# A change to a kernel

A Trainium2 kernel in raw Bass. Each change is traced through the code before it is run; then its result is given, and at the end why.

## The inputs

From the reference program:

~~~python
D_MODEL = 1024
BATCH = 1
SEQ = 512
DEPTH = 2
DEC_BATCH = 8
DEC_SEQ = 16
PAST_LEN = 256
CHUNK = 64
N_EVEN = (DEPTH + 1) // 2
N_ODD = DEPTH // 2
RMS_EPS = 1e-6
LN_EPS = 1e-5
CONF_DIM = 512
CONF_WIDTH = 31
SSD_HEADS = 8
SSD_HEAD_DIM = 64
SSD_DIM = SSD_HEADS * SSD_HEAD_DIM
SSD_STATE = 128
SSD_GROUPS = 2
SSD_CONV = 4
SSD_XBC = SSD_DIM + 2 * SSD_GROUPS * SSD_STATE
SSD_CHUNK = CHUNK
EV_PROJ = 2 * CONF_DIM + SSD_DIM + SSD_XBC + SSD_HEADS
EV_MIX = CONF_DIM + SSD_DIM
SC_DIM = 512
SC_WIDTH = 3
FOX_HEADS = 8
FOX_HEAD_DIM = 64
FOX_DIM = FOX_HEADS * FOX_HEAD_DIM
Q_BLOCK = 128
OD_PROJ = 3 * SC_DIM + 3 * FOX_DIM + FOX_HEADS
OD_MIX = SC_DIM + FOX_DIM
MEM_TOKENS = 256
MEM_HEADS = 4
MEM_HEAD_DIM = 128
MEM_DIM = MEM_HEADS * MEM_HEAD_DIM
FFN_DIM = -(-8 * D_MODEL // (3 * 256)) * 256
kernel_name = 'hybrid_stream_encoder_step'
~~~

The reference program's inputs, by name, type and shape:

~~~text
x_prompt: float32 [1, 512, 1024]
x_sample: float32 [8, 16, 1024]
state_conf_conv: float32 [1, 8, 30, 512]
state_ssd_conv: float32 [1, 8, 3, 1024]
state_ssd: float32 [1, 8, 8, 64, 128]
state_sconv: float32 [1, 8, 2, 512]
cache_fox_k: float32 [1, 8, 256, 8, 64]
cache_fox_v: float32 [1, 8, 256, 8, 64]
cache_fox_logf: float32 [1, 8, 256, 8]
cache_mem_k: float32 [2, 8, 256, 4, 128]
cache_mem_v: float32 [2, 8, 256, 4, 128]
mem_prompt: float32 [1, 256, 1024]
norm_mix_g: float32 [2, 1024]
norm_cross_g: float32 [2, 1024]
norm_mem_g: float32 [2, 1024]
norm_ffn_g: float32 [2, 1024]
ev_w_in: float32 [1, 1024, 2568]
ev_w_out: float32 [1, 1024, 1024]
conf_dw_w: float32 [1, 31, 512]
conf_dw_b: float32 [1, 512]
conf_ln_g: float32 [1, 512]
conf_ln_b: float32 [1, 512]
ssd_conv_w: float32 [1, 4, 1024]
ssd_conv_b: float32 [1, 1024]
ssd_dt_bias: float32 [1, 8]
ssd_a_log: float32 [1, 8]
ssd_d: float32 [1, 8]
ssd_norm_g: float32 [1, 512]
od_w_in: float32 [1, 1024, 3080]
od_w_out: float32 [1, 1024, 1024]
sconv_w: float32 [1, 3, 512]
fox_q_norm_g: float32 [1, 64]
fox_k_norm_g: float32 [1, 64]
fox_f_bias: float32 [1, 8]
xa_wq: float32 [2, 1024, 512]
xa_wk: float32 [2, 1024, 512]
xa_wv: float32 [2, 1024, 512]
xa_wo: float32 [2, 512, 1024]
xa_q_norm_g: float32 [2, 128]
xa_k_norm_g: float32 [2, 128]
ffn_w1: float32 [2, 1024, 2816]
ffn_w3: float32 [2, 1024, 2816]
ffn_w2: float32 [2, 2816, 1024]
~~~

## The kernel

This version passes the check below. Parts that the changes do not touch are left out, as marked.

~~~python
from contextlib import ExitStack
import numpy as np
import concourse.bass as bass
from concourse import mybir
F32 = mybir.dt.float32
F32R = mybir.dt.float32r
ALU = mybir.AluOpType
ACT = mybir.ActivationFunctionType
AX_X = mybir.AxisListType.X
P = 128
D = 1024
KD = D // P
SEQ, REQ, STEP = 512, 8, 16
NS = REQ * STEP
T = SEQ + NS
PAST = 256
HID = 2816
KH = HID // P
HALF = KH // 2
KS = 6
CONF, CW = 512, 31
XBC, XW = 1024, 4
SC, SW = 512, 3
NH = 8
HD = 64
MH, MT = 4, 256
CPROMPT, CREQ = CW - 1 + SEQ, CW - 1 + STEP
CONF_ROW = CPROMPT + REQ * CREQ
XPROMPT, XREQ = XW - 1 + SEQ, XW - 1 + STEP
XBC_ROW = XPROMPT + REQ * XREQ
SPROMPT, SREQ = SW - 1 + SEQ, SW - 1 + STEP
SC_ROW = SPROMPT + REQ * SREQ
NCH = T // P
NSEG = SEQ // P + REQ
KALL = PAST + STEP
NEG = -1e30
RING = 4
WCH = 2048
LAYERS = 2
CONST = {}
def _place(table, name, n):
    table[name] = (table.get("_", 0), n)
    table["_"] = table.get("_", 0) + n
for _n, _w in (("ident", P), ("ones", P), ("half", P), ("cmask", P), ("lmask", P), ("smask", P),
               ("d8", NH), ("nd8", NH), ("sel", 4 * P), ("nd16", P), ("req", REQ), ("negwin", 240), ("r16", P), ("m16", STEP)):
    _place(CONST, _n, _w)
PAR = {}
for _n, _w in (("mix0", KD), ("mix1", KD), ("cross0", KD), ("cross1", KD), ("mem0", KD), ("mem1", KD),
               ("ffn0", KD), ("ffn1", KD), ("cw", 4 * CW), ("cb", 4), ("lng", 4), ("lnb", 4),
               ("xw", KD * XW), ("xb", KD), ("gn", 4), ("sw", 4 * SW), ("fq", 1), ("fk", 1),
               ("xq0", 1), ("xq1", 1), ("xk0", 1), ("xk1", 1), ("dskip", 4),
               ("dtb", 1), ("alog", 1), ("fb", 1), ("wdt", KD * NH), ("wf", KD * NH)):
    _place(PAR, _n, _w)
SCAN_TILES = 5 * (NCH - 1) + 4 + REQ
TILE = {}
for _n, _c in (("glu", 8), ("mk0", 4), ("mv0", 2), ("mk1", 4), ("mv1", 2), ("xbc", 8), ("dt", 1), ("z", 4),
               ("tok", 2), ("scan", SCAN_TILES), ("evout", 8),
# ... lines 58 to 72 left out
def summed(m):
    return m + 1 + (4 if m >= 24 else 0)
CHUNKS, CHUNK, PIECE0 = [], {}, {"_": 0}
def _chunks(name, count, width, ends):
    CHUNK[name] = len(CHUNKS)
    CHUNKS.extend(("w_" + name, i, width, ends(i)) for i in range(count))
def _pairs(tile):
    return lambda i: TILE0[tile] + 2 * i + 2
def _cross_ffn(l):
    _chunks("q" + l, 2, WCH, _pairs("q" + l))
    _chunks("wo" + l, 4, 4 * 256, _pairs("wo" + l))
    for half in "ab":
        for name in ("up" + l + half, "down" + l + half):
            PIECE0[name] = PIECE0["_"]
            count, width = (HALF, WCH) if name[0] == "u" else (KD, HALF * P)
            PIECE0["_"] += 2 * count
            _chunks(name, count, width, lambda i: -(PIECE0[name] + 2 * i + 2))
# ... lines 90 to 103 left out
FOX_ITEMS = [(h, qt) for h in range(NH) for qt in range(4)]
NFOX = 4 * NH + REQ
NX = 10
SCALE_X = 128 ** -0.5
def build(nc, dram):
    ctx = ExitStack()
    with ctx:
        def sb(name, shape):
            return ctx.enter_context(nc.sbuf_tensor(name, shape, F32))
        def sem(name):
            return ctx.enter_context(nc.semaphore(name))
        const = sb("const", [P, CONST["_"]])
        par = sb("par", [P, PAR["_"]])
        def cst(name, rows=P):
            o, n = CONST[name]
            return const[0:rows, o:o + n]
        def pr(name, i=0, rows=P):
            o = PAR[name][0] + i
            return par[0:rows, o:o + 1]
# ... lines 123 to 136 left out
        ARENA = 24064
        with nc.sbuf_tensor("h", [P, KD, T], F32) as h:
            with nc.sbuf_tensor("arena", [P, ARENA], F32) as arena:
                pass
        hs = ctx.enter_context(nc.sbuf_tensor("h_split", [P, 2, KD, T], F32R))
        gs = ctx.enter_context(nc.sbuf_tensor("g_split", [P, 2, HALF, T], F32R))
        ws = ctx.enter_context(nc.sbuf_tensor("w_split", [P, 2, 2, KD * P], F32R))
        assert 2 * KD * T + 2 * HALF * T + 4 * KD * P <= KD * T + ARENA
        class Region:
            def __init__(self, at=0):
                self.at = at
            def __call__(self, *shape, rows=P):
                n = int(np.prod(shape))
                v = arena[0:rows, self.at:self.at + n]
                self.at += n
                assert self.at <= ARENA, self.at
                names = "abcd"[:len(shape)]
                if len(shape) > 1:
                    v = v.rearrange(f"p ({' '.join(names)}) -> p {' '.join(names)}",
                                    **{c: s for c, s in zip(names[1:], shape[1:])})
                return v
        r = Region()
        aglu = r(4, CONF_ROW)
        xbcp = r(KD, XBC_ROW)
        scan_room = r.at
        zs = r(4, T)
        memx = arena[:, scan_room:scan_room + KD * MT].rearrange("p (k m) -> p k m", k=KD)
        acc = r(4, T)
        xbcc = r(KD, T)
        xbcc_at = r.at - KD * T
        memh = arena[:, xbcc_at:xbcc_at + LAYERS * KD * MT].rearrange("p (l k m) -> p l k m", l=LAYERS, k=KD)
        hT = r(512)
        xdt = r(512)
# ... lines 170 to 176 left out
        ysc = r(4, P)
        assert r.at <= scan_room
        r = Region(scan_room + 4 * T)
        Pm = r(NH, P)
        Ee = r(4, P)
        assert r.at <= xbcc_at
        r = Region()
        cgu = r(4, SC_ROW)
        cacc = r(4, T)
        fqk = r(8, T)
        fv = r(NCH, 512)
        kc = r(2, 4, PAST)
        vc = r(2, 2, 512)
        qblk = r(2, 640)
        flog = r(REQ, KALL, rows=NH)
        fcr = r(REQ, KALL, rows=NH)
        fcp = r(SEQ, rows=NH)
        fl = r(T, rows=NH)
        fqd = r(2, NH, STEP, rows=NH)
        r = Region()
        xq = r(4, T)
        xo = r(4, T)
        xkc = r(4, 2, MH, MT)
        xvc = r(4, 2, 2, 512)
        xqb = r(REQ, 320)
        wf = work[:, :, :].rearrange("p a b -> p (a b)")
        fP = wf[:, 0:3 * 512].rearrange("p (b m) -> p b m", b=3)
        xP = wf[:, 0:3 * 512].rearrange("p (b s m) -> p b s m", b=3, s=2)
        fPT = xPT = wf[:, 3 * 512:5 * 512].rearrange("p (b k m) -> p b k m", b=2, k=4)
        assert 5 * 512 <= 4 * T
        G = [ctx.enter_context(nc.psum_tensor(f"G{i}", [P, 1024], F32)) for i in range(2)]
        S = ctx.enter_context(nc.psum_tensor("S", [P, 2, 512], F32))
        Q = ctx.enter_context(nc.psum_tensor("Q", [P, 2, 512], F32))
        QF = Q[:, :, :].rearrange("p a b -> p (a b)")
        HT = T // 2
        GF = [G[i][:, 512 - HT:512 + HT] for i in range(2)]
        high, split = sem("high"), sem("split")
        half_used = sem("half_used")
        h_raw, h_hi = sem("h_raw"), sem("h_hi")
        const_in, x_in, mem_in, pads_in = sem("const_in"), sem("x_in"), sem("mem_in"), sem("pads_in")
        chunk_in = [sem(f"chunk_in{i}") for i in range(RING)]
        tile_done = sem("tile_done")
        read = [sem(f"read{i}") for i in range(2)]
        S_done, Q_done = sem("S_done"), sem("Q_done")
        S_read = [sem(f"S_read{i}") for i in range(2)]
        Q_read = [sem(f"Q_read{i}") for i in range(2)]
        act_self, dve_self = sem("act_self"), sem("dve_self")
        sq_ready, sq_used = sem("sq_ready"), sem("sq_used")
        stat_read, rstd_ready = sem("stat_read"), sem("rstd_ready")
        applied = sem("applied")
        mk_applied, pool_self = sem("mk_applied"), sem("pool_self")
        small_ready, outs = sem("small_ready"), sem("outs")
        conv, xconv, xbc_done = sem("conv"), sem("xconv"), sem("xbc_done")
        mixed = sem("mixed")
        dt_abs, dt_log, cs_ready, de_ready = map(sem, ("dt_abs", "dt_log", "cs_ready", "de_ready"))
        state_in, xdte_ready, gated, hT_zero = map(sem, ("state_in", "xdte_ready", "gated", "hT_zero"))
        neg_ready, prob_ready, qblk_ready = map(sem, ("neg_ready", "prob_ready", "qblk_ready"))
        keys_in = [sem(f"keys_in{i}") for i in range(2)]
        values_in = [sem(f"values_in{i}") for i in range(2)]
        xcache_in = [sem(f"xcache_in{i}") for i in range(4)]
        sc_in, flog_in, f_abs, f_log, f_ready, fcum_ready, gbc = map(
            sem, ("sc_in", "flog_in", "f_abs", "f_log", "f_ready", "fcum_ready", "gbc"))
        block = ctx.enter_context(nc.Block())
        CONV_OUTS = 8 + 16
        SCAN_OUTS = CONV_OUTS + 2 + 2
        ODD_OUTS = SCAN_OUTS + 8 + 3
        def tile_wait(eng, n):
            eng.wait_ge(tile_done, n + 1)
        def read_wait(eng, n):
            eng.wait_ge(read[n % 2], n // 2 + 1)
        def padded(buf, j, pad, prompt, req, off):
            a = buf[:, j, off:off + SEQ]
            b = buf[:, j, prompt:prompt + REQ * req].rearrange("p (r t) -> p r t", r=REQ)
            return a, b[:, :, off:off + STEP]
        def raw_tile(k):
            return (tmp, sq)[k // 2 % 2][:, k % 2, :]
        def piece(name, u, s):
            up = name[0] == "u"
            w = ring[:, (CHUNK[name] + u) % RING, 0:WCH if up else HALF * P]\
                .rearrange("p (k n) -> p k n", k=KD if up else HALF)
            src = w[:, :, s * P:(s + 1) * P] if up else w[:, s * KS:HALF if s else KS]
            KT = src.shape[1]
            parts = [ws[:, s, part, 0:KT * P].rearrange("p (k n) -> p k n", k=KT) for part in range(2)]
            return src, parts[0], parts[1]
        def runs(ap):
            return ap.rearrange("p (r t) -> p r t", r=REQ)
        @block.sync
        def _(sp):
# ... lines 265 to 267 left out
            def load(c, idx, free):
                array, _, width, _ = CHUNKS[c]
                if free is not None:
                    done, count = free
                    sp.wait_ge(done, count)
                sp.dma_start(ring[:, c % RING, 0:width], dram[array][idx].rearrange("a p n -> (a p) n"))\
                    .then_inc(chunk_in[c % RING], 16)
            def slot_free(c):
                if c < RING:
                    return None
                count = CHUNKS[c - RING][3]
                return (tile_done, count) if count > 0 else (split, -count)
            c = 0
            while c < len(CHUNKS):
                name, idx = CHUNKS[c][0][2:], CHUNKS[c][1]
                if name in PIECE0:
                    count = HALF if name[0] == "u" else KD
                    for u in range(RING):
                        load(c + u, slice(u, u + 1), slot_free(c + u))
# ... lines 287 to 300 left out
            def store(dst, src):
                pool.dma_start(dst, src).then_inc(outs, 16)
                stores[0] += 1
            def stores_landed():
                pool.wait_ge(outs, 16 * stores[0])
# ... lines 306 to 346 left out
            def cross_caches(l, after):
                tile_wait(pool, after)
                for n in range(4):
                    pool.dma_start(xkc[:, n], dram["mem_k"][l, n]).then_inc(xcache_in[n], 16)
                    pool.dma_start(xvc[:, n], dram["mem_v"][l, n]).then_inc(xcache_in[n], 16)
# ... lines 352 to 357 left out
            def fox_keys(rq):
                if rq >= 2:
                    pool.wait_ge(S_done, 2 * NCH + NX + 4 * NH + rq - 1)
                pool.dma_start(kc[:, rq % 2], dram["fox_k"][rq]).then_inc(keys_in[rq % 2], 16)
            def fox_values(rq):
                if rq >= 2:
                    tile_wait(pool, TILE0["fo"] + 4 * NH + rq - 2)
                pool.dma_start(vc[:, rq % 2], dram["fox_v"][rq]).then_inc(values_in[rq % 2], 16)
# ... lines 366 to 395 left out
        def _(pe):
            nsq, nready, nstat = [0], [0], [0]
            nS, nQ = [0, 0], [0, 0]
            def mm(out, lhsT, rhs, start, stop, **kw):
                return nc.tensor.matmul(out, lhsT, rhs, start=start, stop=stop, **kw)
            def chunk(c):
                pe.wait_ge(chunk_in[c % RING], 16 * (c // RING + 1))
                return c % RING
            def begin(n, before=None):
                pe.wait_ge(read[n % 2], n // 2 if before is None else before)
                return G[n % 2]
            def project(n, wslot, col, KT, rhs, cols=256, width=T, normed=None):
                out = begin(n)
                wide = min(512, width)
                for k in range(KT):
                    if normed is not None:
                        pe.wait_ge(applied, normed + k)
                    w = ring[:, wslot, k * cols + col:k * cols + col + P]
                    first, last = k == 0, k == KT - 1
                    m = mm(out[:, 0:wide], w, rhs(k)[:, 0:wide], first, last)
                    if width > 512:
                        m = mm(out[:, 512:width], w, rhs(k)[:, 512:width], first, last)
                m.then_inc(tile_done, 1)
            def split_product(n, slot, p, KT, rhs, before=None, normed=None, start=0, stop=True):
                if start == 0:
                    begin(n, before)
                out = GF[n % 2]
                pe.wait_ge(split, p + 1)
                for k in range(KT):
                    if normed is not None:
                        pe.wait_ge(applied, normed + k)
                    for wpart, xpart in ((0, 0), (0, 1), (1, 0)):
                        w = ws[:, slot, wpart, k * P:(k + 1) * P]
                        for f in range(2):
                            fr = slice(f * HT, (f + 1) * HT)
                            m = mm(out[:, fr], w, rhs[:, xpart, start + k, fr],
                                   k == 0 and start == 0 and wpart + xpart == 0,
                                   stop and k == KT - 1 and wpart == 1)
                m.then_inc(tile_done if stop else half_used, 1)
            def rows(buf):
                return lambda k: buf[:, k, :]
# ... lines 437 to 451 left out
            def fill_S(b):
                pe.wait_ge(S_read[b], nS[b])
                nS[b] += 1
            def fill_Q(b):
                pe.wait_ge(Q_read[b], nQ[b])
                nQ[b] += 1
            pe.wait_ge(const_in, 32)
            ones, ident = cst("ones"), cst("ident")
            def projections(name, tiles, KT, rhs, cols=256, after=None, norm=None):
                normed = APPLIED[norm] - KD + 1 if norm else None
                for n in range(tiles):
                    if n % 2 == 0:
                        s = chunk(CHUNK[name] + n // 2)
                    project(TILE0[name] + n, s, n % 2 * P, KT, rhs, cols=cols, normed=None if n else normed)
                    if after:
                        after(n)
            def lagged_stat(n):
                if n:
                    stat(n - 1, KD, ones)
            def narrow(name, wname):
                out = begin(TILE0[name])
                o = PAR[wname][0]
                for k in range(KD):
                    w = par[:, o + k * NH:o + (k + 1) * NH]
                    mm(out[0:NH, 0:512], w, h[:, k, 0:512], k == 0, k == KD - 1)
                    m = mm(out[0:NH, 512:T], w, h[:, k, 512:T], k == 0, k == KD - 1)
                m.then_inc(tile_done, 1)
            def frame_major(n, lhs, sa, sc):
                out = begin(n)
                for k in range(KD):
                    mm(out[:, 0:256], lhs(k), ring[:, sa, k * 256:(k + 1) * 256], k == 0, k == KD - 1,
                       skip_group_check=True)
                    m = mm(out[:, 256:512], lhs(k), ring[:, sc, k * 256:(k + 1) * 256], False, k == KD - 1,
                           skip_group_check=True)
                m.then_inc(tile_done, 1)
# ... lines 487 to 594 left out
            def cross_and_ffn(l):
                stat(KD - 1, KD, ones)
                projections(f"q{l}", 4, KD, rows(h), norm=f"cross{l}", after=lambda n: n and stat(0, 1, ones))
                stat(0, 1, ones)
                pe.wait_ge(applied, APPLIED[f"q{l}.3"])
                pe.wait_ge(stat_read, nstat[0])
                def scores(it):
# ... lines 602 to 605 left out
                    for sl in range(2):
                        o = S[:, b, sl * MT:(sl + 1) * MT]
                        if it < 8:
                            qt, hh = it // 2, 2 * (it % 2) + sl
                            m = mm(o, xq[:, hh, qt * P:(qt + 1) * P], mkT[:, l, hh, :], True, True)
                            continue
                        pair = 2 * (it - 8) + sl
# ... lines 613 to 618 left out
                def transposes(it):
                    b = it % 2
                    fill_Q(b)
                    pe.wait_ge(prob_ready, (NX + NFOX) * l + it + 1)
                    for k in range(4):
                        m = nc.tensor.transpose(Q[:, b, k * P:(k + 1) * P],
                                                xP[:, it % 3, k // 2, k % 2 * P:(k % 2 + 1) * P], ident)
                    m.then_inc(Q_done, 1)
                def values(it):
# ... lines 628 to 630 left out
                    for sl in range(2):
# ... lines 632 to 638 left out
                        for e in range(2):
                            for hh in range(MH):
                                at = e * 64 + hh * STEP
                                for kh in range(2):
                                    m = mm(out[:, sl * P + at:sl * P + at + STEP],
                                           xvc[:, pair, e, kh, hh * P:(hh + 1) * P],
                                           xPT[:, b, 2 * sl + kh, at:at + STEP], kh == 0, kh == 1)
                    m.then_inc(tile_done, 1)
                for it in range(NX + 3):
# ... lines 648 to 654 left out
                read_wait(pe, TILE0[f"xo{l}"] + NX - 1)
                projections(f"wo{l}", 8, 4, rows(xo), after=lagged_stat)
                stat(KD - 1, KD, ones)
                for half in "ab":
                    t0, p0 = TILE0[f"up{l}{half}"], PIECE0[f"up{l}{half}"]
                    first = APPLIED[f"ffn{l}"] - KD + 1 if half == "a" else None
                    for j in range(2):
                        split_product(t0 + j, j, p0 + j, KD, hs, normed=first if j == 0 else None)
                    with pe.Fori(1, HALF) as i:
                        for j in range(2):
                            split_product(t0 + j, j, i * 2 + (p0 + j), KD, hs, before=i + (t0 + j) // 2)
                    t0, p0 = TILE0[f"down{l}{half}"], PIECE0[f"down{l}{half}"]
                    read_wait(pe, t0 - 1)
                    def down(j, i=0, before=None):
                        n, p = t0 + j, i * 4 + (p0 + 2 * j)
                        split_product(n, 0, p, KS, gs, before=before, stop=False)
                        split_product(n, 1, p + 1, HALF - KS, gs, start=KS)
                    if l == 0 and half == "b":
                        for j in range(KD):
                            down(j)
                            lagged_stat(j)
                        stat(KD - 1, KD, ones)
                    else:
                        with pe.Fori(0, KD // 2) as i:
                            for j in range(2):
                                down(j, i, before=i + (t0 + j) // 2)
            pe.wait_ge(mixed, 4)
            pe.wait_ge(applied, APPLIED["gn1"])
            projections("evout", 8, KD, rows(h), after=lagged_stat)
            cross_and_ffn(0)
            projections("cgu", 8, KD, rows(h), norm="mix1")
            narrow("f", "wf")
            projections("gb", 4, KD, rows(h))
            projections("fqk", 8, KD, rows(h), after=lambda n: n and stat(0, 1, cst("half")))
            stat(0, 1, cst("half"))
            sa, sc = chunk(CHUNK["fv"]), chunk(CHUNK["fv"] + 1)
            for c in range(NCH):
                frame_major(TILE0["fv"] + c, lambda k: h[:, k, c * P:(c + 1) * P], sa, sc)
            pe.wait_ge(applied, APPLIED["fqk.7"])
            read_wait(pe, TILE0["fv"] + NCH - 2)
            read_wait(pe, TILE0["fv"] + NCH - 1)
            pe.wait_ge(fcum_ready, 1)
            pe.wait_ge(stat_read, nstat[0])
            d8, nd8 = cst("d8", NH), cst("nd8", NH)
            nd16 = cst("nd16", NH)
            def fox_scores(it):
                b = it % 2
                fill_S(b)
                if it < 4 * NH:
                    hh, qt = FOX_ITEMS[it]
                    e, j, w = hh % 2, hh // 2, (qt + 1) * P
                    o, fr = S[:, b, 0:w], slice(qt * P, (qt + 1) * P)
                    mm(o, fqk[64 * e:64 * e + 64, j, fr], fqk[64 * e:64 * e + 64, 4 + j, 0:w], True, False,
                       skip_group_check=True)
                    mm(o, fcp[:, fr], d8[:, hh:hh + 1].broadcast_to([NH, w]), False, False,
                       skip_group_check=True)
                    mm(o, nd8[:, hh:hh + 1].broadcast_to([NH, P]), fcp[:, 0:w], False, False,
                       skip_group_check=True)
                    m = mm(S[:, b, qt * P:w], ident, cst("cmask"), False, True, skip_group_check=True)
                else:
                    rq = it - 4 * NH
                    old, new = S[:, b, 0:PAST], S[:, b, PAST:PAST + P]
                    pe.wait_ge(qblk_ready, 1 + rq + 1)
                    pe.wait_ge(keys_in[rq % 2], 16 * (rq // 2 + 1))
                    for j in range(4):
                        w = qblk[:, rq % 2, j * P:(j + 1) * P]
                        mm(old, w, kc[:, rq % 2, j, :], j == 0, False, skip_group_check=True)
                        mm(new, w, fqk[:, 4 + j, SEQ:T], False, False, skip_group_check=True)
                    mm(S[:, b, 0:384], fqd[:, rq % 2, :, :].rearrange("p a b -> p (a b)"),
                       ones[0:NH, 0:1].broadcast_to([NH, 384]), False, False, skip_group_check=True)
                    mm(old, nd16, fcr[:, rq, 0:PAST], False, False, skip_group_check=True)
                    mm(new, nd16, fcr[:, :, PAST:KALL], False, False, skip_group_check=True)
                    o = CONST["negwin"][0] + (REQ - 1 - rq) * STEP
                    mm(new, ones[0:1, :], const[0:1, o:o + P], False, False, skip_group_check=True)
                    m = mm(new[:, rq * STEP:(rq + 1) * STEP], cst("r16", STEP), cst("m16", STEP), False, True,
                           skip_group_check=True)
                m.then_inc(S_done, 1)
            def fox_tiles(it):
                return FOX_ITEMS[it][1] + 1 if it < 4 * NH else 3
            def fox_transposes(it):
                b = it % 2
                fill_Q(b)
                pe.wait_ge(prob_ready, NX + it + 1)
                for k in range(fox_tiles(it)):
                    m = nc.tensor.transpose(Q[:, b, k * P:(k + 1) * P], fP[:, it % 3, k * P:(k + 1) * P], ident)
                m.then_inc(Q_done, 1)
# ... lines 741 to 772 left out
        def _(act):
            nsq, nsum, nstat, nself = [0], [0], [0], [0]
            def A(*a, **k):
                return nc.scalar.activation(*a, **k)
            def own(ins):
                ins.then_inc(act_self, 1)
                nself[0] += 1
                act.wait_ge(act_self, nself[0])
            def square(src, width=T):
                if nsq[0] >= 2:
                    act.wait_ge(sq_used, summed(nsq[0] - 2))
                A(sq[:, nsq[0] % 2, 0:width], src, ACT.Square).then_inc(sq_ready, 1)
                nsq[0] += 1
            def sums(tiles):
                nsum[0] += tiles
                act.wait_ge(sq_used, nsum[0])
                m = nstat[0]
                if m >= 2:
                    by_pool, count = NORM[m - 2]
                    act.wait_ge(mk_applied if by_pool else applied, count)
                nstat[0] += 1
                return rstd[:, m % 2, :]
            def inv_std(tiles, scale, eps=0, width=T):
                r = sums(tiles)[:, 0:width]
                A(r, QF[:, 0:width], ACT.Ln, scale=scale, bias=small[:, eps:eps + 1]).then_inc(stat_read, 1)
                act.wait_ge(stat_read, nstat[0])
                A(r, r, ACT.Exp, scale=-0.5).then_inc(rstd_ready, 1)
            def evacuate(dst, n, func=ACT.Copy, width=T):
                tile_wait(act, n)
                A(dst, G[n % 2][:, 0:width], func).then_inc(read[n % 2], 1)
            def head_norms(dst, n0, tiles, scale, width=T):
                for j in range(tiles):
                    evacuate(dst(j), n0 + j, width=width)
                    read_wait(act, n0 + j)
                    square(dst(j), width)
                    if j:
                        inv_std(1, scale, width=width)
                inv_std(1, scale, width=width)
            def high_part(name, u, s, done, count, i=0):
                c = CHUNK[name] + u
                if s == 0:
                    act.wait_ge(chunk_in[c % RING], i * 16 + 16 * (c // RING + 1))
                act.wait_ge(done, count)
                src, hi, _ = piece(name, u, s)
                A(hi, src, ACT.Copy).then_inc(high, 1)
            def residual_squares(name, after=None):
                for j in range(KD):
                    read_wait(act, TILE0[name] + j)
                    square(x[:, j, :])
                    if after:
                        after(j)
                inv_std(KD, 1.0 / D)
# ... lines 825 to 830 left out
            for j in range(4):
                if j >= 2:
                    read_wait(act, t0 + 2 * (j - 2) + 1)
                evacuate(tmp[:, j % 2, :], t0 + 2 * j, ACT.Sigmoid)
                if j == 0:
# ... lines 836 to 904 left out
                def exps(it):
                    b, i = it % 2, first + it
                    act.wait_ge(neg_ready, i + 1)
                    act.wait_ge(Q_done, 2 * NCH + i - 2)
                    for sl in range(2):
                        m = A(xP[:, it % 3, sl, :], S[:, b, sl * MT:(sl + 1) * MT], ACT.Exp, scale=SCALE_X,
                              bias=stats[:, b, 2 + sl:3 + sl], accum_out=stats[:, b, 4 + sl:5 + sl])
                    m.then_inc(S_read[b], 1)
                def turned(it):
                    b, i = it % 2, first + it
                    act.wait_ge(Q_done, 2 * NCH + i + 1)
                    if it >= 2:
                        tile_wait(act, TILE0[f"xo{l}"] + it - 2)
                    A(xPT[:, b, :, :].rearrange("p a b -> p (a b)"), Q[:, b, :], ACT.Copy)\
                        .then_inc(Q_read[b], 1)
# ... lines 920 to 929 left out
                def gate(j, n, step=0):
                    act.wait_ge(read[(n + 1) % 2], step * RING + (n - 3) // 2 + 1)
                    act.wait_ge(tile_done, step * (2 * RING) + n + 1)
                    A(tmp[:, j % 2, :], GF[n % 2], ACT.Silu).then_inc(read[n % 2], 1)
# ... lines 934 to 936 left out
                    def tiles(u, i=0):
                        for s in range(2):
                            n = t0 + 2 * u + s
                            if s == 0:
                                gate(u, n, i)
                            nxt = (up, u + 1) if u < HALF - 1 else (down, 0)
                            high_part(*nxt, s, tile_done, i * (2 * RING) + n + 1, i)
# ... lines 944 to 960 left out
            for j in range(4):
                if j >= 2:
                    read_wait(act, t0 + 2 * (j - 2) + 1)
                evacuate(tmp[:, j % 2, :], t0 + 2 * j)
            act.wait_ge(f_abs, 1)
# ... lines 966 to 970 left out
            def fox_width(it):
                return (FOX_ITEMS[it][1] + 1) * P if it < 4 * NH else 384
            def fox_exps(it):
                b, i, w = it % 2, NX + it, fox_width(it)
                act.wait_ge(neg_ready, i + 1)
                act.wait_ge(Q_done, 2 * NCH + i - 2)
                A(fP[:, it % 3, 0:w], S[:, b, 0:w], ACT.Exp, bias=stats[:, b, 2:3],
                  accum_out=stats[:, b, 4:5]).then_inc(S_read[b], 1)
            def fox_turned(it):
                b, i, w = it % 2, NX + it, fox_width(it)
                act.wait_ge(Q_done, 2 * NCH + i + 1)
                if it >= 2:
                    tile_wait(act, TILE0["fo"] + it - 2)
                A(fPT[:, b, :, :].rearrange("p a b -> p (a b)")[:, 0:w], Q[:, b, 0:w], ACT.Copy)\
                    .then_inc(Q_read[b], 1)
# ... lines 986 to 993 left out
        def _(dve):
            v = nc.vector
            nself, nnorm = [0], [0]
            def own(ins):
                ins.then_inc(dve_self, 1)
                nself[0] += 1
                dve.wait_ge(dve_self, nself[0])
            def norm(pairs, gain, width=T):
                m = nnorm[0]
                dve.wait_ge(rstd_ready, m + 1)
                for j, (dst, src) in enumerate(pairs):
                    v.scalar_tensor_tensor(out=dst, in0=src, scalar=gain(j), in1=rstd[:, m % 2, 0:width],
                                           op0=ALU.mult, op1=ALU.mult).then_inc(applied, 1)
                nnorm[0] += 1
            def norm_x(name):
                norm([(h[:, k, :], x[:, k, :]) for k in range(KD)], lambda k: pr(name, k))
            def add_residual(name, after=None):
                for j in range(KD):
                    n = TILE0[name] + j
                    tile_wait(dve, n)
                    v.tensor_tensor(x[:, j, :], x[:, j, :], G[n % 2][:, 0:T], ALU.add)\
                        .then_inc(read[n % 2], 1)
                    if after:
                        after(j)
            def low_part(name, u, s, i=0):
                dve.wait_ge(high, i * (2 * RING) + (PIECE0[name] + 2 * u + s + 1))
                src, hi, lo = piece(name, u, s)
                v.tensor_tensor(lo, src, hi.bitcast(F32), ALU.subtract).then_inc(split, 1)
# ... lines 1022 to 1064 left out
            for j in range(KD):
# ... lines 1066 to 1069 left out
                for w in range(XW):
                    for i in range(2):
# ... lines 1072 to 1074 left out
                        else:
                            dve.wait_ge(xconv, done - 1)
                            ins = v.scalar_tensor_tensor(out=out[i], in0=src, scalar=pr("xw", j * XW + w),
                                                         in1=out[i], op0=ALU.mult, op1=ALU.add)
                        ins.then_inc(xconv, 1)
                        done += 1
            n = TILE0["dt"]
# ... lines 1082 to 1102 left out
            for at, w, s0, ns in ((0, P, 0, 4), (SEQ, STEP, 4, REQ)):
                seg = lambda row: dtb[:, row, at:at + w * ns].rearrange("p (s t) -> p s t", s=ns)
                ins = v.tensor_tensor(seg(2), seg(3), csend[:, s0:s0 + ns].unsqueeze(2).broadcast_to([NH, ns, w]),
                                      ALU.subtract)
            ins.then_inc(cs_ready, 1)
            m = nnorm[0]
            dve.wait_ge(rstd_ready, m + 1)
# ... lines 1110 to 1123 left out
            for c in range(NCH):
# ... lines 1125 to 1142 left out
                for gr in range(2):
                    dve.wait_ge(S_read[gr], c + 1)
                    ins = v.tensor_tensor(Pm[:, 4 * gr:4 * gr + 4, :], Lm[:, 4 * gr:4 * gr + 4, :],
                                          Q[:, 0, gr * P:(gr + 1) * P].unsqueeze(1).broadcast_to([P, 4, P]),
                                          ALU.mult)
                ins.then_inc(Q_read[0], 1)
                tile_wait(dve, n + 3)
                dve.wait_ge(Q_read[1], c + 1)
# ... lines 1151 to 1171 left out
                own(ins)
                v.tensor_tensor(h[:, 4:8, fr], h[:, 4:8, fr], zs[:, :, fr], ALU.mult).then_inc(gated, 1)
                n += 5
            dve.wait_ge(gated, NCH)
            for gr in range(2):
                norm([(h[:, 4 + 2 * gr + k, :],) * 2 for k in range(2)], lambda k: pr("gn", 2 * gr + k))
            def cross_and_ffn(l):
# ... lines 1179 to 1184 left out
                for hh in range(MH):
                    ins = v.tensor_copy(xqb[:, :, hh * 80:hh * 80 + STEP], runs(xq[:, hh, SEQ:T]))
                ins.then_inc(qblk_ready, 1)
                first = (NX + NFOX) * l
                def maxima(it):
                    b, i = it % 2, first + it
                    dve.wait_ge(S_done, 2 * NCH + i + 1)
                    own(v.tensor_reduce(stats[:, b, 0:2], S[:, b, :].rearrange("p (s m) -> p s m", s=2),
                                        AX_X, ALU.max))
                    v.tensor_scalar(stats[:, b, 2:4], stats[:, b, 0:2], -SCALE_X, None, ALU.mult)\
                        .then_inc(neg_ready, 1)
                def normalise(it):
                    b, i = it % 2, first + it
                    dve.wait_ge(S_read[b], NCH + i // 2 + 1)
                    own(v.reciprocal(stats[:, b, 6:8], stats[:, b, 4:6]))
                    v.tensor_tensor(xP[:, it % 3, :, :], xP[:, it % 3, :, :],
                                    stats[:, b, 6:8].unsqueeze(2).broadcast_to([P, 2, MT]), ALU.mult)\
                        .then_inc(prob_ready, 1)
                def results(it):
# ... lines 1204 to 1210 left out
                    else:
                        for sl in range(2):
                            at = SEQ + (2 * (it - 8) + sl) * 2 * STEP
                            for e in range(2):
                                src = o[:, sl * P + e * 64:sl * P + e * 64 + 64]
                                ins = v.tensor_copy(xo[:, :, at + e * STEP:at + (e + 1) * STEP],
                                                    src.rearrange("p (h t) -> p h t", h=MH))
                    ins.then_inc(read[n % 2], 1)
                for it in range(NX + 3):
                    if it < NX:
# ... lines 1221 to 1240 left out
                def gated_tile(j, n, step=0):
                    at = bass.ds(step * (RING * T) + j * T, T)
                    raw, hi, lo = tmp[:, j % 2, :], gf[:, 0, at], gf[:, 1, at]
                    own = step * (2 * RING) + (nself[0] + 2 * j)
                    dve.wait_ge(read[n % 2], step * RING + n // 2 + 1)
                    dve.wait_ge(tile_done, step * (2 * RING) + n + 2)
                    v.tensor_tensor(raw, raw, GF[(n + 1) % 2], ALU.mult).then_inc(dve_self, 1)
                    dve.wait_ge(dve_self, own + 1)
                    v.tensor_copy(hi, raw).then_inc(dve_self, 1)
                    dve.wait_ge(dve_self, own + 2)
                    v.tensor_tensor(lo, raw, hi.bitcast(F32), ALU.subtract).then_inc(read[(n + 1) % 2], 1)
                for half in "ab":
                    up, down = f"up{l}{half}", f"down{l}{half}"
                    t0 = TILE0[up]
                    def tiles(u, i=0):
                        nxt = (up, u + 1) if u < HALF - 1 else (down, 0)
                        low_part(*nxt, 0, i)
                        gated_tile(u, t0 + 2 * u, i)
                        low_part(*nxt, 1, i)
                    with dve.Fori(0, HALF // RING) as i:
                        for u in range(RING):
                            tiles(u, i)
                    for u in range(HALF // RING * RING, HALF):
                        tiles(u)
                    nself[0] += 2 * HALF
                    for j in range(KD):
                        n = TILE0[down] + j
# ... lines 1268 to 1299 left out
            for w in range(SW):
                for i in range(8):
# ... lines 1302 to 1304 left out
                    if w == 0:
                        ins = v.tensor_scalar(out, src, pr("sw", j * SW), None, ALU.mult)
                    else:
                        dve.wait_ge(gbc, done - 7)
                        ins = v.scalar_tensor_tensor(out=out, in0=src, scalar=pr("sw", j * SW + w), in1=out,
                                                     op0=ALU.mult, op1=ALU.add)
                    ins.then_inc(gbc, 1)
                    done += 1
            dve.wait_ge(f_log, 1)
            v.scalar_tensor_tensor(out=fl, in0=tmp[0:NH, 0, :], scalar=0.0, in1=tmp[0:NH, 1, :],
                                   op0=ALU.min, op1=ALU.subtract).then_inc(f_ready, 1)
            dve.wait_ge(f_ready, 1)
            dve.wait_ge(flog_in, 16)
            own(v.tensor_copy(flog[:, :, PAST:KALL], runs(fl[:, SEQ:T])))
            v.tensor_tensor_scan(out=fcp, data0=one.broadcast_to([NH, SEQ]), data1=fl[:, 0:SEQ], initial=0.0,
                                 op0=ALU.mult, op1=ALU.add)
            for rq in range(REQ):
                ins = v.tensor_tensor_scan(out=fcr[:, rq, :], data0=one.broadcast_to([NH, KALL]), data1=flog[:, rq, :],
                                           initial=0.0, op0=ALU.mult, op1=ALU.add)
            ins.then_inc(fcum_ready, 1)
            v.memset(qblk, 0.0)
            dve.wait_ge(gbc, done)
            for j in range(4):
                n = TILE0["gb"] + j
                tile_wait(dve, n)
                v.tensor_tensor(cacc[:, j, :], cacc[:, j, :], G[n % 2][:, 0:T], ALU.mult).then_inc(read[n % 2], 1)
            for j in range(8):
                norm([(fqk[:, j, :],) * 2], lambda _: small[:, 4:5] if j < 4 else pr("fk"))
            dve.wait_ge(applied, APPLIED["fqk.7"])
            dve.wait_ge(fcum_ready, 1)
            def fox_queries(rq):
                b = rq % 2
                if rq >= 2:
                    dve.wait_ge(S_done, 2 * NCH + NX + 4 * NH + rq - 1)
                for e in range(2):
                    half = slice(64 * e, 64 * e + 64)
                    v.tensor_copy(qblk[half, b, :].rearrange("p (j s) -> p j s", s=160)
                                  [:, :, STEP * e:STEP * (e + 1)],
                                  fqk[half, 0:4, SEQ + rq * STEP:SEQ + (rq + 1) * STEP])
                v.tensor_tensor(fqd[:, b, :, :], cst("d8", NH).unsqueeze(2).broadcast_to([NH, NH, STEP]),
                                fcr[:, rq, PAST:KALL].unsqueeze(1).broadcast_to([NH, NH, STEP]), ALU.mult)\
                    .then_inc(qblk_ready, 1)
            def fox_width(it):
                return (FOX_ITEMS[it][1] + 1) * P if it < 4 * NH else 384
            def fox_maxima(it):
                b, i = it % 2, NX + it
                dve.wait_ge(S_done, 2 * NCH + i + 1)
                own(v.tensor_reduce(stats[:, b, 0:1], S[:, b, 0:fox_width(it)], AX_X, ALU.max))
                v.tensor_scalar(stats[:, b, 2:3], stats[:, b, 0:1], -1.0, None, ALU.mult).then_inc(neg_ready, 1)
            def fox_normalise(it):
                b, i, w = it % 2, NX + it, fox_width(it)
                dve.wait_ge(S_read[b], NCH + i // 2 + 1)
                own(v.reciprocal(stats[:, b, 6:7], stats[:, b, 4:5]))
                v.tensor_scalar(fP[:, it % 3, 0:w], fP[:, it % 3, 0:w], stats[:, b, 6:7], None, ALU.mult)\
                    .then_inc(prob_ready, 1)
            def fox_results(it):
                n = TILE0["fo"] + it
                tile_wait(dve, n)
                if it < 4 * NH:
                    hh, qt = FOX_ITEMS[it]
                    half = slice(64 * (hh % 2), 64 * (hh % 2) + 64)
                    ins = v.tensor_copy(h[half, 4 + hh // 2, qt * P:(qt + 1) * P], G[n % 2][half, 0:P])
                else:
                    at = SEQ + (it - 4 * NH) * STEP
                    for e in range(2):
                        half = slice(64 * e, 64 * e + 64)
                        ins = v.tensor_copy(h[half, 4:8, at:at + STEP],
                                            G[n % 2][half, 0:P].rearrange("p (j c) -> p j c", j=4)
                                            [:, :, STEP * e:STEP * (e + 1)])
                ins.then_inc(read[n % 2], 1)
            for it in range(NFOX + 3):
                if 0 <= it + 1 - 4 * NH < REQ:
                    fox_queries(it + 1 - 4 * NH)
                if it < NFOX:
                    fox_maxima(it)
                if 1 <= it <= NFOX:
                    fox_normalise(it - 1)
                if it >= 3:
                    fox_results(it - 3)
            add_residual("odout")
            cross_and_ffn(1)
def _feature_major(a):
    return a.T.reshape(-1, P, a.shape[0]).transpose(1, 0, 2)
def _cols(a):
    return a.reshape(-1, P).T
def _weights(w, width=256):
    K, N = w.shape
    return w.reshape(K // P, P, N // width, width).transpose(2, 1, 0, 3).reshape(N // width, P, -1)
def _paired(a, b):
    K = a.shape[0]
    return np.stack([a.reshape(K, -1, P), b.reshape(K, -1, P)], axis=2).reshape(K, -1)
def _constants():
    c = np.zeros((P, CONST["_"]), np.float32)
    def put(name, a):
        o = CONST[name][0]
        c[0:a.shape[0], o:o + a.shape[1]] = a
    i, j = np.arange(P)[:, None], np.arange(P)[None, :]
    eight = np.arange(NH)
    put("ident", i == j)
    put("ones", np.ones((P, P)))
    put("half", i // HD == j // HD)
    put("cmask", np.where(j <= i, 0.0, NEG))
    put("lmask", np.where(i <= j, 0.0, NEG))
    put("smask", np.where((i <= j) & (i // STEP == j // STEP), 0.0, NEG))
    put("d8", eight[:, None] == eight)
    put("nd8", np.where(eight[:, None] == eight, -1.0, 0.0))
    put("req", i // STEP == np.arange(REQ))
    put("negwin", np.where(np.arange(240) // STEP == REQ - 1, 0.0, NEG)[None, :])
    put("r16", i[:STEP] == j % STEP)
    put("m16", np.where(j[:, :STEP] <= i[:STEP], 0.0, NEG))
    put("sel", eight[:, None] == np.repeat(eight, HD))
    put("nd16", np.where(eight[:, None] == np.repeat(eight, STEP), -1.0, 0.0))
    return c
def kernel(**inputs):
    import concourse.bacc as bacc
    from concourse.bass_utils import run_bass_kernel_spmd
    a = {k: np.asarray(v) for k, v in inputs.items()}
    f32 = np.float32
    par = np.zeros((P, PAR["_"]), f32)
    def put(name, m):
        o = PAR[name][0]
        par[0:m.shape[0], o:o + m.shape[1]] = m
# ... lines 1427 to 1442 left out
    put("fq", np.tile(a["fox_q_norm_g"][0], 2)[:, None])
    put("fk", np.tile(a["fox_k_norm_g"][0], 2)[:, None])
    put("dskip", _cols(np.repeat(a["ssd_d"][0], HD)))
    put("dtb", a["ssd_dt_bias"][0][:, None])
    put("alog", a["ssd_a_log"][0][:, None])
# ... lines 1448 to 1451 left out
    arrays = {
        "par": par,
        "const": _constants(),
        "x": _feature_major(np.concatenate([a["x_prompt"][0], a["x_sample"].reshape(NS, D)])),
        "mem": _feature_major(a["mem_prompt"][0]),
        "conf_state": a["state_conf_conv"][0].reshape(REQ, CW - 1, 4, P).transpose(3, 2, 0, 1),
# ... lines 1458 to 1497 left out
    dram = {k[3:]: nc.dram_tensor(k, v.shape, F32, kind="ExternalInput").ap() for k, v in arrays.items()}
    for k, s in out_shapes.items():
        dram[k] = nc.dram_tensor(k, s, F32, kind="ExternalOutput").ap()
# ... lines 1501 to 1509 left out
    return tuple(np.ascontiguousarray(v) for v in (
        y[:SEQ].reshape(1, SEQ, D), y[SEQ:].reshape(REQ, STEP, D),
        prompt_state(r["o_conf_p"]), run_state(r["o_conf_s"]),
        prompt_state(r["o_xbc_p"]), run_state(r["o_xbc_s"]),
        r["o_ssd_p"].T.reshape(1, 1, NH, HD, P),
        r["o_ssd_s"].transpose(1, 2, 0).reshape(1, REQ, NH, HD, P),
# ... lines 1516 to 1523 left out
~~~

## The check

Each version is built for the chip and then run in the instruction-level simulator with its race detector on. The run must end, and the outputs must be finite and agree with the reference within bounds. A version can fail by a data race, a semaphore race, a deadlock, NaN or inf, wrong values, a read of memory that it has not written, or a refusal by the build. The simulator fills memory that was never written with NaN and refuses most reads of bytes that still belong to an earlier tile.

## Change 1, to the kernel above

~~~diff
--- before.py
+++ after.py
@@ -188,7 +188,11 @@
         kc = r(2, 4, PAST)
         vc = r(2, 2, 512)
         qblk = r(2, 640)
+        flog_at = r.at
         flog = r(REQ, KALL, rows=NH)
+        BR = 32 + NH
+        fdif = arena[0:BR, flog_at:flog_at + 4 * SEQ].rearrange("p (b f s) -> p b f s", b=2, f=2)
+        assert 4 * SEQ <= REQ * KALL
         fcr = r(REQ, KALL, rows=NH)
         fcp = r(SEQ, rows=NH)
         fl = r(T, rows=NH)
@@ -230,6 +234,7 @@
         mixed = sem("mixed")
         dt_abs, dt_log, cs_ready, de_ready = map(sem, ("dt_abs", "dt_log", "cs_ready", "de_ready"))
         state_in, xdte_ready, gated, hT_zero = map(sem, ("state_in", "xdte_ready", "gated", "hT_zero"))
+        fdif_ready = sem("fdif_ready")
         neg_ready, prob_ready, qblk_ready = map(sem, ("neg_ready", "prob_ready", "qblk_ready"))
         keys_in = [sem(f"keys_in{i}") for i in range(2)]
         values_in = [sem(f"values_in{i}") for i in range(2)]
@@ -664,10 +669,11 @@
                         for j in range(2):
                             split_product(t0 + j, j, i * 2 + (p0 + j), KD, hs, before=i + (t0 + j) // 2)
                     t0, p0 = TILE0[f"down{l}{half}"], PIECE0[f"down{l}{half}"]
-                    read_wait(pe, t0 - 1)
+                    read_wait(pe, t0 - 2 * HALF + 2 * KS - 1)
                     def down(j, i=0, before=None):
                         n, p = t0 + j, i * 4 + (p0 + 2 * j)
                         split_product(n, 0, p, KS, gs, before=before, stop=False)
+                        read_wait(pe, t0 - 1)
                         split_product(n, 1, p + 1, HALF - KS, gs, start=KS)
                     if l == 0 and half == "b":
                         for j in range(KD):
@@ -695,7 +701,6 @@
             read_wait(pe, TILE0["fv"] + NCH - 1)
             pe.wait_ge(fcum_ready, 1)
             pe.wait_ge(stat_read, nstat[0])
-            d8, nd8 = cst("d8", NH), cst("nd8", NH)
             nd16 = cst("nd16", NH)
             def fox_scores(it):
                 b = it % 2
@@ -706,10 +711,9 @@
                     o, fr = S[:, b, 0:w], slice(qt * P, (qt + 1) * P)
                     mm(o, fqk[64 * e:64 * e + 64, j, fr], fqk[64 * e:64 * e + 64, 4 + j, 0:w], True, False,
                        skip_group_check=True)
-                    mm(o, fcp[:, fr], d8[:, hh:hh + 1].broadcast_to([NH, w]), False, False,
-                       skip_group_check=True)
-                    mm(o, nd8[:, hh:hh + 1].broadcast_to([NH, P]), fcp[:, 0:w], False, False,
-                       skip_group_check=True)
+                    if qt == 0:
+                        pe.wait_ge(fdif_ready, hh + 1)
+                    mm(o, fdif[:, hh % 2, 0, fr], fdif[:, hh % 2, 1, 0:w], False, False, skip_group_check=True)
                     m = mm(S[:, b, qt * P:w], ident, cst("cmask"), False, True, skip_group_check=True)
                 else:
                     rq = it - 4 * NH
@@ -1321,7 +1325,14 @@
             for rq in range(REQ):
                 ins = v.tensor_tensor_scan(out=fcr[:, rq, :], data0=one.broadcast_to([NH, KALL]), data1=flog[:, rq, :],
                                            initial=0.0, op0=ALU.mult, op1=ALU.add)
-            ins.then_inc(fcum_ready, 1)
+            own(ins)
+            own(v.memset(fdif, 0.0))
+            v.memset(fdif[32:BR, :, 0, :], -1.0)
+            v.memset(fdif[0:NH, :, 1, :], 1.0).then_inc(fcum_ready, 1)
+            def head_factors(hh):
+                one_hot = cst("d8", NH)[:, hh:hh + 1]
+                v.tensor_scalar(fdif[0:NH, hh % 2, 0, :], fcp, one_hot, None, ALU.mult)
+                v.tensor_scalar(fdif[32:BR, hh % 2, 1, :], fcp, one_hot, None, ALU.mult).then_inc(fdif_ready, 1)
             v.memset(qblk, 0.0)
             dve.wait_ge(gbc, done)
             for j in range(4):
@@ -1332,6 +1343,8 @@
                 norm([(fqk[:, j, :],) * 2], lambda _: small[:, 4:5] if j < 4 else pr("fk"))
             dve.wait_ge(applied, APPLIED["fqk.7"])
             dve.wait_ge(fcum_ready, 1)
+            for hh in range(2):
+                head_factors(hh)
             def fox_queries(rq):
                 b = rq % 2
                 if rq >= 2:
@@ -1377,6 +1390,8 @@
                     fox_queries(it + 1 - 4 * NH)
                 if it < NFOX:
                     fox_maxima(it)
+                if it < 4 * NH and it % 4 == 0 and 2 <= it // 4 + 1 < NH:
+                    head_factors(it // 4 + 1)
                 if 1 <= it <= NFOX:
                     fox_normalise(it - 1)
                 if it >= 3:
~~~

### Trace

1. The diff, hunk by hunk.
- Hunk 1: adds `fdif`, a view of `arena[0:40, flog_at:flog_at + 2048]`, shape [40, 2, 2, 512], over `flog` ([8, 8, 272]).
- Hunk 2: adds the semaphore `fdif_ready`.
- Hunk 3: TensorE's wait before the down projections becomes `read_wait(pe, t0 - 11)`; `read_wait(pe, t0 - 1)` moves between the two `split_product` calls. Touches `gs`, `GF`, `read`.
- Hunk 4: drops the names `d8`, `nd8` on TensorE.
- Hunk 5: two matmuls on `fcp` become one on `fdif[:, hh % 2]` with K = 40, into `S[:, b, 0:w]`, waiting on `fdif_ready`.
- Hunk 6: `own(ins)` after the scans, three memsets of `fdif`, `fcum_ready` moved to the last memset, new `head_factors`.
- Hunk 7: heads 0 and 1 are prepared before the loop.
- Hunk 8: `head_factors(it // 4 + 1)` at it = 4, 8, ..., 24.

2. Space and aliasing. 2048 <= 8 × 272 = 2176, so `fdif` stays inside the columns of `flog` and does not reach `fcr`; no region moves. Is `flog` still live when overwritten? Its writers are a DMA behind `dve.wait_ge(flog_in, 16)` and an owned copy; its printed readers are the eight scans, and `own(ins)` waits for the last before the memset. Partitions 8 to 39 of these columns are new. `flog_at` = 2632 + 2560 + 5120 + 3200 + 2048 + 2048 + 1280 = 18888. Earlier owners: the layer-0 caches `xvc` (13312 to 21504) and the aliased `ws`, which in arena terms starts at 10240 + 14080 − 5120 = 19200. `qblk` (17608 to 18888, all partitions) overlays `gs`. The `ws` writers are ScalarE `high_part` and VectorE `low_part`, read by TensorE in layer 0's down tiles. VectorE has by then waited `f_log`, which follows the `f` tile, a later TensorE completion than those reads; matmuls complete in program order, as the Trainium skill page "TensorE: Matmul & The Clock Gate" states. The order holds for all 40 partitions alike.

3. Hunk 3, numbers. KH = 22, HALF = 11, KS = 6. Up tiles run from tu to tu + 21, and t0 = tu + 22. `gated_tile(u, n = tu + 2u)` ends by writing `lo` of `gs` row u with `.then_inc(read[(n + 1) % 2], 1)`. The first product reads rows 0 to 5, so it needs the read of tile tu + 11. The new wait is t0 − 22 + 12 − 1 = tu + 11, exactly that tile. The second product reads rows 6 to 10 and needs tile tu + 21 = t0 − 1, which the moved wait supplies on every call, a constant also valid in `Fori`.

4. Does the first product overwrite a PSUM tile still being read? It calls `begin(n, before)`. For down tile t0 it waits `read[t0 % 2] >= t0 // 2` (trip i = 0: `before = 0 + t0 // 2`), the read of tile t0 − 2 = tu + 20, ScalarE's Silu of `GF[n % 2]`. Tile t0 + 1 needs the read of t0 − 1, which `begin` waits for. Meanwhile VectorE reads the other G tensor, other banks. Deadlock? `gated_tile(10)` needs `tile_done >= tu + 22` and the Silu read, neither dependent on a down tile. `low_part(down, 0, 0)` precedes it and needs `tile_done` of tu + 20. No cycle forms. Each `read` parity has ordered increments: tile tu + 13's increment comes from VectorE after tu + 11's, if that parity carries only VectorE here, which the alternation gives.

5. The arithmetic of hunk 5. Old: out[q, k] += fcp[hh, q] − fcp[hh, k]. New: sum over p of fdif[p, b, 0, q] × fdif[p, b, 1, k]. Rows 0 to 7: (fcp × one_hot)[p, q] × 1.0 gives fcp[hh, q]. Rows 32 to 39: −1.0 × (fcp × one_hot)[p − 32, k] gives −fcp[hh, k]. Rows 8 to 31 are 0 × 0 from the first memset. The sum matches. The stationary operand is [40, 128], the moving [40, w <= 512], both from partition 0; the output stays in one bank with `start` False, after the first matmul's `True`.

6. The memsets. The zero fill is owned before the two constant fills, which touch disjoint bytes ([32:40, :, 0] and [0:8, :, 1]). For heads 0 and 1 `head_factors` writes [0:8, b, 0] and [32:40, b, 1], whose previous writer is the owned zero fill. `dve.wait_ge(fcum_ready, 1)` precedes the first call and covers the last memset. `fcp` and `fcr` were scanned before the owned last scan. TensorE's `fcum_ready` wait now fires later than before, still a single increment.

7. Operand legality. The second `tensor_scalar` reads `fcp` and the pointer `one_hot` from partitions 0 to 7 and writes partitions 32 to 39. The hang and refusal rules of the Trainium skill page "VectorE: DVE Perf Modes" concern inputs that start differently; both inputs here start at partition 0. Start 32 is a quadrant boundary and 8 partitions fit inside it. `one_hot` is fp32 [8, 1], loaded with the constants.

8. `fdif_ready` counts. Heads 0 and 1 give 1 and 2; head hh (2 to 7) is written at it = 4(hh − 1) and gives hh + 1. TensorE waits hh + 1 at item 4hh. All increments come from VectorE in order, on the second of two writes; the first write precedes it in the strict FIFO queue. Deadlock? Head 2 at it = 4 needs only `fox_maxima(4)`, which needs scores of item 4 (head 1, count 2, already given). Head 7 at it = 24 serves item 28. At it = 28, 8 < NH fails, no call. No cycle.

9. Write after read on the slot. Head 2 overwrites slot 0, read by TensorE for items 0 to 3. It is issued after `fox_maxima(4)`, which holds `dve.wait_ge(S_done, 2 * NCH + i + 1)` with i = NX + 4: items 0 to 4 complete. Middle trip: head 4 at it = 12, slot 0 last read by items 8 to 11, covered. Head 7 at it = 24, slot 1 last read by items 20 to 23, covered. Item 4(hh − 1) onward reads the other slot.

10. Later users. The layer-1 `xvc` loads cover these columns; their `after` argument lies in lines left out. The last `fdif` read (item 31) precedes the `kc` and `fcr` reads of items 32 to 39 on TensorE. Any store of `flog` to DRAM would also lie in omitted lines; the printed code shows `f_ready` on `fl` only.

11. Weighing. No printed line yields a fault. The riskiest new accesses are the slot rewrite in `head_factors`, closed by the `S_done` wait in `fox_maxima`, and the early down product, closed by `read_wait(pe, t0 - 11)` and `begin`. Residual doubt: same-engine ordering of the −1.0 memset and the `fcp` scan through later instructions' semaphores, the partition-shifted write, and unseen users of `flog`. The forecast is a pass.

Verdict before the run: it passes the check (chance of passing: 77 in 100).

### Result

The version failed with a data race.

~~~text
PsumBankConflict: PSUM bank conflict (core 0): PE WRITE(S) and the earlier PE WRITE(S) both use PSUM bank 4, partitions 0-31, and nothing orders them: the earlier instruction is PE instruction #4876 and engine PE is only synchronized with PE instructions through #4869. PSUM collision: two Tensor Engine matmuls from different row tiles (stationary operands at SBUF partitions 64 and 0, tiling mode 64x128) write the same PSUM bank quadrant (partitions 0-127 and 0-127) without ordering. The PE array runs different row tiles of one tiling mode concurrently; on trn2 this is NRT error 1004 (PSUM_COLLISION) at 4 or more fp32 columns per matmul and silently wrong sums at 1-2 columns.
Prior Instruction I-3885 :  PE Matmult wait:S[S_read0]>=12 out=[dt.float32@S_set:[[1024, 128], [1, 128]]] in=[dt.float32@arena_set+1547848:[[24064, 64], [1, 128]], dt.float32@arena_set+1545288:[[24064, 64], [1, 128]]] start_tensor_calc=True stop_tensor_calc=False tile_size=(64, 128) tile_position=(64, 0) 
Current Instruction I-3887 :  PE Matmult wait:S[fdif_ready]>=2 out=[dt.float32@S_set:[[1024, 128], [1, 128]]] in=[dt.float32@arena_set+19784:[[24064, 40], [1, 128]], dt.float32@arena_set+19272:[[24064, 40], [1, 128]]] start_tensor_calc=False stop_tensor_calc=False tile_size=(64, 128) tile_position=(0, 0) 
~~~

## Trying a fix

The prior write is the score matmul of head 1, `qt` 0: `e` is 1, so its K = 64 operands start at partition 64, row tile (64, 0) of mode 64x128. The current one waits `fdif_ready` >= 2 and has K = `BR` = 40 rows from partition 0. That rounds up to a 64-row tile, so it is tile (0, 0) of the same mode. Both add into `S[:, b, 0:w]`, bank 4, and queue order does not keep two row tiles of one mode apart. The old `fcp` matmuls had K = 8, a 32-row tile and another mode; `BR = 32 + NH` set the fault off. Every odd head has it. A repair must leave mode 64x128: with the second block at partition 64, K is 72, a full 128-row tile like `cmask`'s, and one matmul remains.

~~~diff
--- before.py
+++ after.py
@@ -191,5 +191,5 @@
         flog_at = r.at
         flog = r(REQ, KALL, rows=NH)
-        BR = 32 + NH
+        BR = 64 + NH
         fdif = arena[0:BR, flog_at:flog_at + 4 * SEQ].rearrange("p (b f s) -> p b f s", b=2, f=2)
         assert 4 * SEQ <= REQ * KALL
@@ -1328,10 +1328,10 @@
             own(ins)
             own(v.memset(fdif, 0.0))
-            v.memset(fdif[32:BR, :, 0, :], -1.0)
+            v.memset(fdif[64:BR, :, 0, :], -1.0)
             v.memset(fdif[0:NH, :, 1, :], 1.0).then_inc(fcum_ready, 1)
             def head_factors(hh):
                 one_hot = cst("d8", NH)[:, hh:hh + 1]
                 v.tensor_scalar(fdif[0:NH, hh % 2, 0, :], fcp, one_hot, None, ALU.mult)
-                v.tensor_scalar(fdif[32:BR, hh % 2, 1, :], fcp, one_hot, None, ALU.mult).then_inc(fdif_ready, 1)
+                v.tensor_scalar(fdif[64:BR, hh % 2, 1, :], fcp, one_hot, None, ALU.mult).then_inc(fdif_ready, 1)
             v.memset(qblk, 0.0)
             dve.wait_ge(gbc, done)
~~~

K = 72 takes the whole array's rows, so within one item no second row tile of mode 64x128 writes the bank. Rows 8 to 63 are zero in both factors and add nothing; columns, counts and waits stay. New are partitions 40 to 71 of the `flog` columns, whose earlier owners use all partitions and are done by then. The slot rewrites from head 2 on come after the failing item; their `S_done` wait covers them. A pass is likely. Chance of passing: 88 in 100.

The patched version passed the check.

The run confirms that the 72-row matmul clears the reported collision and keeps outputs within bounds, race detector on; it was not run on a chip. This cures the fault: the one-matmul form and every wait stay. It gives up only the smaller row count; `nd8` stays as a constant that no printed line reads. Hunk 3 was not tested alone. "Both add" is false: the earlier matmul has `start_tensor_calc=True` and overwrites. "A repair must leave mode 64x128" is too strict: for odd heads the factors could instead start at partition 64, in the row tile of the `fqk` operands, or a wait could order the two matmuls. That the earlier owners of partitions 40 to 71 are done by then rests partly on left-out lines, since the increment of `f_log` is not printed; the run raised no race there.

## Why change 1 failed

The rule is in the message, and the Trainium skill page "PSUM — Partial Sum Buffer" agrees: different row tiles of one tiling mode must not write one bank × quadrant unsynchronised. By that page a chip is harmed too.

The `fqk` matmul of odd heads was the same before the change. Its old neighbours on `fcp` had 8 rows, likely a smaller tiling mode; their tile size is not printed.

The trace in hindsight. Step 5 stopped short: "The stationary operand is [40, 128], the moving [40, w <= 512], both from partition 0; the output stays in one bank". Those words are true, but the step did not ask what orders this matmul against the other writers of that bank. Step 11's "No printed line yields a fault" was false for the same reason. The predecessor's slice `64 * e:64 * e + 64` was in view, and the row count growing from 8 to 40, beyond one 32-row strip, was the printed sign.

Step 2 miscounted: `fv` is 5 × 512 = 2560, not 3200, so `flog_at` is 18248 and `qblk` spans 16968 to 18248. `fdif` (18248 to 20296) overlays `gs` as well as `ws`, which step 2 missed even by its own count, since 18888 lies below 19200. This did not cause the failure, and the patched version passes with that overlay.

To carry over. When a change adds a matmul that writes a PSUM bank, or alters the row count or start partition of one, compare its row count and start partition with those of the neighbouring matmuls into that bank, for every value of the loop index. Two row tiles of one tiling mode at different start partitions that write one bank × quadrant can collide unless they are ordered; queue order alone is not enough.
